# A change to a kernel

A Trainium2 kernel in Tile. Each change is traced through the code before it is run; then its result is given, and at the end why.

## The inputs

From the reference program:

~~~python
D_MODEL = 1024
BATCH = 1
SEQ = 512
DEPTH = 1
SSM_HEADS = 16
SSM_HEAD_DIM = 64
SSM_WIDTH = SSM_HEADS * SSM_HEAD_DIM
SSM_GROUPS = 2
SSM_STATE = 128
CONV_WIDTH = 4
CHUNK = 128
CONV_DIM = SSM_WIDTH + 2 * SSM_GROUPS * SSM_STATE
ATT_HEADS = 16
ATT_HEAD_DIM = 64
ATT_WIDTH = ATT_HEADS * ATT_HEAD_DIM
Q_BLOCK = 128
MIX_WIDTH = SSM_WIDTH + ATT_WIDTH
D_FF = 4 * D_MODEL
SPLITS = [SSM_WIDTH,
          SSM_WIDTH + CONV_DIM,
          SSM_WIDTH + CONV_DIM + SSM_HEADS,
          SSM_WIDTH + CONV_DIM + SSM_HEADS + ATT_WIDTH,
          SSM_WIDTH + CONV_DIM + SSM_HEADS + 2 * ATT_WIDTH,
          SSM_WIDTH + CONV_DIM + SSM_HEADS + 3 * ATT_WIDTH]
IN_COLS = SPLITS[-1] + ATT_HEADS
DEEPNORM_ALPHA = (2.0 * DEPTH) ** 0.25
DEEPNORM_BETA = (8.0 * DEPTH) ** -0.25
LN_EPS = 1e-5
RMS_EPS = 1e-5
HEAD_DIM = 64
N_Q_HEADS = 8
N_KV_HEADS = 2
Q_REP = N_Q_HEADS // N_KV_HEADS
ATTN_WIDTH = N_Q_HEADS * HEAD_DIM
KV_WIDTH = N_KV_HEADS * HEAD_DIM
WINDOW = 128
def setup_inputs(seed=0):
    out = dict(first_inputs(seed))
    for name, value in second_inputs(seed + 1).items():
        if name != "x":
            out[name + "_2"] = value
    return out
def setup_inputs(seed=0):
    import zlib
    import numpy as np
    out = dict(_drawn_inputs(seed))
    spreads = {}
    factors = {'conv_b': 6.241,
     'ln1_b': 2.981,
     'ln2_b': 3.117,
     'b_in_2': 3.012,
     'sinks_2': 50.595,
     'ln_v_g_2': 5.92,
     'ln_v_b_2': 25.869,
     'b_spatial_2': 4.199,
     'b_router_2': 3.664,
     'b_gate_2': 8.0,
     'b_up_2': 8.0,
     'b_down_2': 6.376,
     'ln2_b_2': 2.851,
     'b_out_2': 2.905}
    for name, (base, spread) in spreads.items():
        noise = np.random.default_rng([zlib.crc32(name.encode()), seed]).standard_normal(out[name].shape)
        drawn = base * np.exp(spread * noise) if base else spread * noise
        out[name] = __import__('jax').numpy.asarray(drawn.astype(out[name].dtype))
    for name, factor in factors.items():
        out[name] = (out[name] * factor).astype(out[name].dtype)
    return out
~~~

## The kernel

This version passes the check below. Parts that the changes do not touch are left out, as marked.

~~~python
import math
from contextlib import ExitStack
import numpy as np
import concourse.bass as bass
import concourse.tile as tile
from concourse import mybir
from concourse.masks import make_identity
from concourse._compat import with_exitstack
F32 = mybir.dt.float32
F32R = mybir.dt.float32r
BF16 = mybir.dt.bfloat16
I32 = mybir.dt.int32
U32 = mybir.dt.uint32
AF = mybir.ActivationFunctionType
OP = mybir.AluOpType
AX = mybir.AxisListType
PSUM = bass.MemoryType.PSUM
DRAM = bass.MemoryType.DRAM
P = 128
T = 512
D = 1024
# ... lines 22 to 25 left out
E = 32
# ... lines 27 to 39 left out
def tile_kernel(ctx, tc, I, out, dbg=None):
    nc = tc.nc
    dve, act, pool, pe, sp = nc.vector, nc.scalar, nc.gpsimd, nc.tensor, nc.sync
    def dump(name, ap, idx=None):
        if dbg and name in dbg:
            d = dbg[name] if idx is None else dbg[name][idx]
            sp.dma_start(d, ap)
    const = ctx.enter_context(tc.tile_pool(name="const", bufs=1))
    dram = ctx.enter_context(tc.tile_pool(name="dram", bufs=1, space=DRAM))
    early = ExitStack()
    wring = early.enter_context(tc.tile_pool(name="wring", bufs=1))
    keep = early.enter_context(tc.tile_pool(name="keep", bufs=1))
    cols = const.tile([P, NCOL], F32, name="cols")
    sp.dma_start(cols, I["cols"])
    def col(name, j=0, parts=P):
        o, w = COLS[name]
        return cols[:parts, o + j:o + j + 1]
    ident = const.tile([P, P], F32, name="ident")
    make_identity(nc, ident)
    ones = const.tile([P, P], F32, name="ones")
    dve.memset(ones, 1.0)
    epsc = const.tile([P, 1], F32, name="epsc")
    dve.memset(epsc, EPS)
    iota_e = const.tile([P, E], F32, name="iota_e")
# ... lines 64 to 69 stand in the diff
    pool.memset(strict, 1.0)
    pool.affine_select(strict, strict, pattern=[[1, P]], compare_op=OP.is_gt, fill=0.0, base=0,
                       channel_multiplier=-1)
    onesb = const.tile([P, P], BF16, name="onesb")
    pool.memset(onesb, 1.0)
    mod = const.tile([P, 48], F32, name="mod")
    modp = const.tile([P, 48], F32, name="modp")
    fcol = const.tile([P, 16], F32, name="fcol")
    ysr = [keep.tile([P, T + 4], F32, name=f"ys{j}") for j in range(8)]
    ys = [t[:, 4:] for t in ysr]
    def load_w(src, shape=(8, P)):
        w = wring.tile([P, *shape], F32, name="wraw", tag="wraw", bufs=3)
        sp.dma_start(w, src)
        return w
    def split_w(w, shape=(8, P)):
        h = wring.tile([P, *shape], F32R, name="wh", tag="wh", bufs=2)
        l = wring.tile([P, *shape], F32R, name="wl", tag="wl", bufs=2)
        act.copy(h, w)
# ... lines 88 to 90 left out
        pe.matmul(ps, wh, xh, start=first, stop=False)
        pe.matmul(ps, wh, xl, start=False, stop=False)
        pe.matmul(ps, wl, xh, start=False, stop=last)
# ... lines 94 to 108 left out
    def mix(a_, b_, nb):
        live = [a_, b_]
        while live:
            for g, n in ((a_, 1), (b_, nb)):
# ... lines 113 to 120 left out
    def proj(src, ps, xh, xl, rate=0, gen=None, at=()):
        wh, wl = split_w(load_w(src))
        n = len(xh)
        for k in range(n):
            mm3(ps, wh[:, k], wl[:, k], xh[k], xl[k], k == 0, k == n - 1)
            pump(rate)
            if k in at:
# ... lines 128 to 131 left out
    def row_bcast(ps, cl):
        for c in range(4):
            pe.transpose(ps[:, c * P:(c + 1) * P], cl[:, c:c + 1].to_broadcast([P, P]), ident)
    def rms_rstd(pool_, bankf, acc, dst):
        ps = bankf("prms")
        col_sums(ps, 0, acc)
        c4 = pool_.tile([P, 4], F32, name="rmsc", tag="rmsc", bufs=2)
        act.activation(c4, ps[:, :4], AF.Sqrt, bias=epsc, scale=1.0 / D)
        dve.reciprocal(c4, c4)
        yield
        ps = bankf("prms")
        row_bcast(ps, c4)
        act.copy(dst, ps)
    class Norm:
# ... lines 146 to 150 left out
        def add(self, j, r):
# ... lines 152 to 164 left out
        def finish(self):
            ps = self.bank("pns")
            col_sums(ps, 0, self.S)
            col_sums(ps, 4, self.Q)
            c = self.pool.tile([P, 12], F32, name="nc")
            dve.tensor_scalar(c[:, :8], ps[:, :8], 1.0 / D, None, op0=OP.mult)
            dve.tensor_mul(c[:, 8:], c[:, :4], c[:, :4])
            dve.tensor_sub(c[:, 4:8], c[:, 4:8], c[:, 8:])
            act.activation(c[:, 4:8], c[:, 4:8], AF.Sqrt, bias=epsc)
            dve.reciprocal(c[:, 4:8], c[:, 4:8])
            dve.scalar_tensor_tensor(c[:, 8:], c[:, :4], -1.0, c[:, 4:8], op0=OP.mult, op1=OP.mult)
            self.r, self.m = self.bank("pnr"), self.bank("pnm")
            row_bcast(self.r, c[:, 4:8])
            row_bcast(self.m, c[:, 8:])
# ... lines 179 to 204 left out
    with tc.tile_pool(name="pa0", bufs=1) as pa:
# ... lines 206 to 219 left out
    pool.affine_select(upper, upper, pattern=[[1, P]], compare_op=OP.is_ge, fill=0.0, base=0, channel_multiplier=-1)
    cmask = bcp.tile([P, P], F32, name="cmask")
    dve.memset(cmask, 0.0)
    pool.affine_select(cmask, cmask, pattern=[[1, P]], compare_op=OP.is_ge, fill=NEG, base=0, channel_multiplier=-1)
# ... lines 224 to 246 left out
        ps = bank("pz")
# ... lines 248 to 251 left out
    pf = pf_ctx.enter_context(tc.tile_pool(name="pf", bufs=1, reuse_waits="tile"))
    ND = 34
    def dt_chain(pd):
        def small(name, w=128):
# ... lines 256 to 266 left out
        act.activation(e_, e_, AF.Exp, scale=-1.0)
# ... lines 268 to 307 left out
        rows = pf.tile([32, T], F32, name="rows", tag="u_t")
# ... lines 309 to 312 left out
    def conv(j, raw, last=False):
# ... lines 314 to 317 left out
        for w in range(1, 4):
            dst = raw[:, 4:] if w == 3 else t
# ... lines 320 to 339 left out
        ps = bank("pbc")
# ... lines 341 to 345 left out
    def fox_s(j, b):
# ... lines 347 to 355 left out
        for qb in range(4):
# ... lines 357 to 362 left out
            mx = pf.tile([P, 4], F32, name="mx", tag="mx", bufs=8)
# ... lines 364 to 366 left out
            dve.tensor_tensor_reduce(out=pr[:, qb * P:], in0=ps[:, qb * P:nk], in1=cumd[:, qb], scale=1.0,
                                     scalar=mx[:, 0:1] if qb else NEG, op0=OP.subtract, op1=OP.max,
                                     accum_out=mx[:, 1:2])
# ... lines 370 to 397 left out
        for kb in range(1, 4):
# ... lines 399 to 460 left out
    px = px_ctx.enter_context(tc.tile_pool(name="px", bufs=1, reuse_waits="tile"))
# ... lines 462 to 466 left out
    def ssm_prep():
# ... lines 468 to 490 left out
        for c in range(4):
            xes = []
            for hf in range(2):
# ... lines 494 to 500 left out
                if c < 3:
                    xe = px.tile([P, 512], F32, name="xe", tag="csb", bufs=4)
# ... lines 503 to 563 left out
    pr2 = ctx.enter_context(tc.tile_pool(name="pr2", bufs=1, side="right", reuse_waits="tile"))
    def big(name, i):
        return pr2.tile([P, D], F32, name=name, tag=f"big{i}")
# ... lines 567 to 577 left out
    t2 = [t2b[i // 2][:, (i % 2) * T:(i % 2 + 1) * T] for i in range(8)]
    for ob in range(8):
        ps = bank("pb_")
# ... lines 581 to 588 left out
    with tc.tile_pool(name="p2", bufs=1, reuse_waits="tile") as p2:
# ... lines 590 to 621 left out
    with tc.tile_pool(name="pfi", bufs=1, reuse_waits="tile") as pfi:
# ... lines 623 to 646 left out
    with tc.tile_pool(name="pfo", bufs=1, reuse_waits="tile") as pfo:
        def ff_k(k):
            fh = pfo.tile([P, T], F32R, name="fh", tag="fh", bufs=5)
            fl = pfo.tile([P, T], F32R, name="fl", tag="fl", bufs=5)
# ... lines 651 to 658 left out
        for g in range(2):
            pso = [bank("pfo") for _ in range(4)]
            held = []
            for kk in range(16):
                wh, wl = split_w(load_w(I["w_fo"][g, kk], shape=(2, 512)), shape=(2, 512))
                for k2 in range(2):
                    k = 2 * kk + k2
                    held.append((k, wh[:, k2], wl[:, k2], *ff_k(k)))
                    if k < 28:
                        held_k, wh_, wl_, fh, fl = held.pop()
# ... lines 669 to 680 left out
    sb = pm_ctx.enter_context(tc.tile_pool(name="p4", bufs=1, reuse_waits="tile"))
    pin_ctx = ExitStack()
    pin = pin_ctx.enter_context(tc.tile_pool(name="pin", bufs=1, reuse_waits="tile"))
    m2 = sb.tile([P, 2, 2 * P], F32, name="m2")
    dve.memset(m2, 0.0)
    pool.affine_select(m2[:, :, :P], m2[:, :, :P], pattern=[[0, 2], [1, P]], compare_op=OP.is_gt, fill=NEG, base=0,
                       channel_multiplier=-1)
    pool.affine_select(m2[:, :, P:], m2[:, :, P:], pattern=[[0, 2], [-1, P]], compare_op=OP.is_ge, fill=NEG, base=0,
                       channel_multiplier=1)
# ... lines 690 to 697 left out
        ln12.append(pr2.tile([P, D], F32, name="ln12", tag="wada", bufs=2))
        sp.dma_start(ln12[i][:, None, :], I["ln12"][i:i + 1].partition_broadcast(P))
    iota_pt = pr2.tile([P, 1], F32, name="iota_pt")
    dve.tensor_scalar(iota_pt, iota_p, float(T), None, op0=OP.add)
# ... lines 702 to 706 left out
    selr = pr2.tile([P, E], F32R, name="selr")
# ... lines 708 to 712 left out
    bgu = const.tile([P, D], F32R, name="bgu", tag="csil")
# ... lines 714 to 724 left out
    pool.affine_select(wsp, wsp, pattern=[[0, 8], [1, P]], compare_op=OP.is_ge, fill=0.0, base=0,
                       channel_multiplier=-1)
# ... lines 727 to 759 left out
        for hf in range(2):
# ... lines 761 to 768 left out
        ps = bank("pvt2")
# ... lines 770 to 773 left out
    def att_s(j, b, n0, box):
        kv, h = j // 2, 2 * j + b
        r = slice(b * 64, b * 64 + 64)
        ps = bank("ps2")
        pr = pin.tile([P, 2, 2 * P], F32, name="pr2", tag="pr2", bufs=3)
# ... lines 779 to 789 left out
        for i in range(2):
            sl = slice(max(i * 2 * P, o0), (i + 1) * 2 * P)
# ... lines 792 to 802 left out
    def att_v(j, b, n0, box, yp):
# ... lines 804 to 809 left out
        pt = pin.tile([P, 4, P], F32, name="pt2", tag="pt2", bufs=2)
        act.copy(pt[:, o0 // P:], pst[:, o0:].rearrange("p (c n) -> p c n", n=P))
        yield
        for i in range(2):
            n = n0 + i
            for kk in range(2 if n else 1):
                kb = n - kk
                pe.matmul(yp[r, n * P:(n + 1) * P], vt2[:, kb, kv * 64:kv * 64 + 64],
                          pt[:, 2 * i + 1 - kk], start=kk == 0, stop=kk == 1 or n == 0)
        yield
    def att_all():
        items = [(j, b, n0) for j in range(4) for b in range(2) for n0 in (0, 2)]
        box, yps = [], {}
        for i in range(len(items) + 2):
            if i < len(items):
                att_s(*items[i], box)
                yield
            if i >= 2:
# ... lines 828 to 830 left out
                yield from att_v(j, b, n0, box, yps[j])
                if b == 1 and n0 == 2:
                    act.copy(mix_h(j), yps[j])
                    dve.tensor_sub(mixL[j], yps[j], mixH[j].bitcast(F32))
                    dump("att2", mixH[j].bitcast(F32), j)
    def gate_j(j):
        ps = bank("pgt")
        for c in range(4):
            pe.transpose(ps[:, c * P:(c + 1) * P], gel[j][:, c * P:(c + 1) * P], ident)
# ... lines 840 to 843 left out
        dve.tensor_reduce(gs[:, 0], ps8, axis=AX.X, op=OP.add)
        dve.tensor_scalar(gs[:, 0], gs[:, 0], 1.0 / 64, None, op0=OP.mult)
        dve.tensor_sub(gx, ps8, gs[:, 0].unsqueeze(2).to_broadcast([P, 8, 64]))
        act.square(gq, gx)
        yield
        dve.tensor_reduce(gs[:, 1], gq, axis=AX.X, op=OP.add)
        act.activation(gs[:, 1], gs[:, 1], AF.Sqrt, bias=epsc, scale=1.0 / 64)
        dve.reciprocal(gs[:, 1], gs[:, 1])
        yield
        dve.tensor_mul(gx, gx, gs[:, 1].unsqueeze(2).to_broadcast([P, 8, 64]))
        gx4 = gx.rearrange("p (c a) d -> p c (a d)", c=4)
        dve.tensor_mul(gx4, gx4, lnv[:, 0:1, j * P:(j + 1) * P].to_broadcast([P, 4, P]))
        dve.tensor_add(gx4, gx4, lnv[:, 1:2, j * P:(j + 1) * P].to_broadcast([P, 4, P]))
        yield
        yield
        ps = bank("psg")
# ... lines 860 to 866 left out
        dve.tensor_add(o.rearrange("p (c n) -> p c n", c=4), ps.rearrange("p (c n) -> p c n", c=4),
                       bsp[:, j:j + 1].to_broadcast([P, 4, P]))
# ... lines 869 to 871 left out
    for i in range(8):
        ps = bank("pj2")
        proj(I["w_in2"][i], ps, x2H, x2L, 1)
        if i < 2:
            act.activation(qt2[2 + i], ps, AF.Identity, bias=bq[:, 2 + i:3 + i], scale=0.125)
        elif i < 4:
            act.activation(gel[i], ps, AF.Gelu_apprx_tanh, bias=col("b_in2", 10 + i))
        else:
            act.activation(ug[i - 4], ps, AF.Gelu_apprx_tanh, bias=col("b_in2", 2 + i))
    drain()
    for j in range(4):
        dve.tensor_mul(sg_[j], sg_[j], ug[j])
        dump("sgu", sg_[j], j)
        act.copy(mix_h(4 + j), sg_[j])
        dve.tensor_sub(mixL[4 + j], sg_[j], mixH[4 + j].bitcast(F32))
    pin_ctx.close()
    pm_ctx.close()
    NR1, NR = 11, 14
# ... lines 890 to 896 stand in the diff
                yield name, e, kk
        for i in range(E + 1):
            if i < E:
                yield from mat("w_gate", i)
                yield from mat("w_up", i)
            if i > 0:
                yield from mat("w_down", i - 1)
    regs = {}
    raw_it = raw_order()
    ring = list(range(NR))
    def raw_tile():
        ring.append(ring.pop(0))
        return (er1 if ring[-1] < NR1 else sb).tile([P, 2, D], F32, name="eraw", tag=f"eraw{ring[-1]}")
    def raw_dma(raw, name, e, kk, late=False):
        last = e == E - 1
        if e >= PRE:
            if e not in regs:
                regs[e] = sp.value_load(permi[0:1, e:e + 1], min_val=0, max_val=E - 1)
            e = regs[e]
        src = I[name][bass.ds(e, 1), kk * 256:(kk + 1) * 256, :]
        src = src.rearrange("a (k p) f -> p (a k) f", p=P)
        if late:
            tc.keep_in_program_order(pool.dma_start(raw, src))
        else:
            halves = 2 if (name, kk) == ("w_down", 3) and last else 1
            for q in range(halves):
                ks = slice(2 * q // halves, 2 * (q + 1) // halves)
                sp.dma_start(raw[:, ks], src[:, ks])
    def top_up(n, late=False):
        while len(raws) < n:
            item = next(raw_it, None)
            if item is None:
                return
            raw = raw_tile()
            raw_dma(raw, *item, late)
            raws.append(raw)
    hd = dram.tile([T, D], F32, name="hd")
    accd = dram.tile([T + P, D], F32, name="accd")
    pso = [[bank("po2") for hf in range(2)] for c in range(4)]
    def out2_res(c):
        for hf in range(2):
            for k in range(4):
                pe.matmul(pso[c][hf][:, k * P:(k + 1) * P], x2[4 * hf + k][:, c * P:(c + 1) * P], ident,
                          start=False, stop=False, skip_group_check=True)
    def out2(k, c, w):
        tk = slice(c * P, (c + 1) * P)
        for hf in range(2):
            s_ = slice(hf * 512, (hf + 1) * 512)
            for i, (a_, b_) in enumerate(((mixH, w[0]), (mixL, w[0]), (mixH, w[1]))):
                pe.matmul(pso[c][hf], a_[k][:, tk], b_[:, s_], start=k == 0 and i == 0, stop=k == 7 and i == 2,
                          skip_group_check=True)
    wo = {}
    for k in range(8):
        wo[k] = split_w(load_w(I["w_o2r"][k], shape=(D,)), shape=(D,))
# ... lines 951 to 958 left out
    def out2_end(c):
        for k in (6, 7):
            out2(k, c, wo[k])
    NV = 6
    top = sm.tile([P, 4, 8], F32, name="top")
    tix = sm.tile([P, 4, 8], U32, name="tix")
    tif = sm.tile([P, 4, 4], F32, name="tif")
    lg = sm.tile([P, 4, E], F32, name="lg")
# ... lines 967 to 974 stand in the diff
    def ln3_stats(c):
        bs = sm.tile([P, 2, 6], F32, name="bs", tag="bs", bufs=2)
        mv = mvs[c]
        for hf in range(2):
            dve.bn_stats(bs[:, hf], pso[c][hf])
        dve.bn_aggr(mv[:, :2], bs)
        act.activation(mv[:, 1:2], mv[:, 1:2], AF.Sqrt, bias=epsc)
        dve.reciprocal(mv[:, 1:2], mv[:, 1:2])
        dve.scalar_tensor_tensor(mv[:, 2:3], mv[:, 0:1], -1.0, mv[:, 1:2], op0=OP.mult, op1=OP.mult)
    def ln3(c):
        mv = mvs[c]
        ht[c] = big("ht", c)
        for hf in range(2):
            s_ = slice(hf * 512, (hf + 1) * 512)
            h_ = ht[c][:, s_]
            if c < 2:
                act.activation(h_, pso[c][hf], AF.Identity, bias=mv[:, 2:3], scale=mv[:, 1:2])
                dve.tensor_mul(h_, h_, ln12[0][:, s_])
                pool.tensor_add(h_, h_, ln12[1][:, s_])
            else:
                dve.scalar_tensor_tensor(h_, pso[c][hf], mv[:, 0:1], ln12[0][:, s_], op0=OP.subtract, op1=OP.mult)
                dve.scalar_tensor_tensor(h_, h_, mv[:, 1:2], ln12[1][:, s_], op0=OP.mult, op1=OP.add)
        sp.dma_start(hd[c * P:(c + 1) * P, :], ht[c])
        dump("h2", ht[c], c)
    def route(c):
        hTc = sm.tile([P, 8, P], F32, name="hTc", tag="up" if c % 2 else "gt")
        for q in range(2):
            ps = bank("pht")
            for k in range(4):
                kk = 4 * q + k
                pe.transpose(ps[:, k * P:(k + 1) * P], ht[c][:, kk * P:(kk + 1) * P], ident)
            act.copy(hTc[:, 4 * q:4 * q + 4], ps.rearrange("p (k n) -> p k n", k=4))
        ps = bank("plg")
# ... lines 1008 to 1013 left out
        dve.tensor_tensor(oh[:, 4 * c:4 * c + 4], iota_e[:, None, :].to_broadcast([P, 4, E]),
                          tif[:, c].unsqueeze(2).to_broadcast([P, 4, E]), op=OP.is_equal)
        dve.tensor_reduce(sel[:, c], oh[:, 4 * c:4 * c + 4].rearrange("p k e -> p e k"), axis=AX.X, op=OP.add)
# ... lines 1017 to 1027 left out
    sb = ctx.enter_context(tc.tile_pool(name="t2", bufs=1, reuse_waits="tile"))
# ... lines 1029 to 1036 left out
    ps = bank("ppos")
    for c in range(4):
        for i in range(c + 1):
            pe.matmul(ps[:, c * E:(c + 1) * E], strict if i == c else onesb, selb[:, i], start=i == 0, stop=i == c)
    for i in range(4):
        pe.matmul(ps[:, 4 * E:5 * E], onesb, selb[:, i], start=i == 0, stop=i == 3)
    dve.scalar_tensor_tensor(posm, ps[:, :4 * E].rearrange("p (c e) -> p c e", c=4), 1.0, sel, op0=OP.add, op1=OP.mult)
    dve.tensor_copy(cnt, ps[:, 4 * E:5 * E])
    pps.close()
    pg = ctx.enter_context(tc.tile_pool(name="t2ps", bufs=1, space=PSUM, reuse_waits="tile"))
# ... lines 1047 to 1053 stand in the diff
        dve.tensor_add(t[:, 0], pv[:, :, 0], pv[:, :, 1])
# ... lines 1055 to 1083 stand in the diff
            src_ = src[:, :, lo:hi] if q == 0 else d_
# ... lines 1085 to 1115 stand in the diff
        l = sb.tile([P, D], F32R, name="el", tag="el", bufs=4)
        act.copy(h, raw_k)
        (pool if ns[0] < 4 else dve).tensor_sub(l, raw_k, h.bitcast(F32))
        ns[0] += 1
        return h, l
    want, cap, lent = [0], [NR], []
    def ring_slot(i, shape, dtype=F32):
        return (er1 if i < NR1 else sb).tile(shape, dtype, name="lent", tag=f"eraw{i}")
    def ring_tile(shape, dtype=F32):
# ... lines 1125 to 1129 left out
    def ring_k(k):
        if k % 2 == 0:
            box["raw"] = raws.pop(0)
        yield box["raw"][:, k % 2]
        if k % 2:
            if want[0]:
                want[0] -= 1
                cap[0] -= 1
                lent.append(ring.pop(0))
            top_up(cap[0])
    def loop_k(name, er):
        box["raw"] = []
        def load():
            raw = ring_tile([P, 2, D])
            kk = box["n"]
            box["n"] += 1
            src = I[name][bass.ds(er, 1), kk * 256:(kk + 1) * 256, :]
            sp.dma_start(raw, src.rearrange("a (k p) f -> p (a k) f", p=P))
            box["raw"].append(raw)
        def get(k):
            if k == 0:
                box["n"] = 0
            if k % 2 == 0:
                load()
            yield box["raw"][-1][:, k % 2]
        return get
    def expert_mm(xs, pss, bias=None, sel_=None, mid=None, get=ring_k):
        if bias is not None:
            r = slice(64 * bias, 64 * bias + 64)
            for ps in pss:
                for hf in range(2):
                    pe.matmul(ps[:, hf], sel_[r].to_broadcast([64, P]), bgu[r, hf * 512:(hf + 1) * 512],
                              start=True, stop=False)
        for k in range(8):
            for go in (mid or {}).get(k, ()):
                go()
            for raw in get(k):
                h, l = split_k(raw)
            for (xh, xl), ps in zip(xs, pss):
                for hf in range(2):
                    s_ = slice(hf * 512, (hf + 1) * 512)
# ... lines 1171 to 1179 stand in the diff
        h, l = [operand(tag + n) for n in "HL"] if isinstance(tag, str) else tag
        n = 8 // cuts
        for q in range(cuts):
            ks = slice(q * n, (q + 1) * n)
            for k in range(q * n, (q + 1) * n):
                pe.transpose(ps[:, k], src[:, k * P:(k + 1) * P], ident)
# ... lines 1186 to 1197 stand in the diff
    def epi_gate(pG, g=None):
        g = sm.tile([P, D], F32, name="gt", tag="gt") if g is None else g
        dve.tensor_scalar(g, pG.rearrange("p a b -> p (a b)"), 7.0, None, op0=OP.min)
        act.activation(g, g, AF.Silu, scale=1.702)
        return g
    def epi_up(pU, g, u_=None):
        u_ = sm.tile([P, D], F32, name="up", tag="up") if u_ is None else u_
# ... lines 1205 to 1211 stand in the diff
            ny[0] += 1
# ... lines 1213 to 1228 stand in the diff
            dve.tensor_copy(pb[:, :d_], pa[:, :d_])
            dve.tensor_add(pb[:, d_:], pa[:, d_:], pa[:, :NB - d_])
            pa = pb
# ... lines 1232 to 1244 stand in the diff
            mt = sm.tile([P, NQ, NB], F32, name="mt", tag="gt")
            dve.tensor_tensor(mt, it16[:, q0:q0 + NQ].unsqueeze(2).to_broadcast([P, NQ, NB]),
                              rk[:, None, :].to_broadcast([P, NQ, NB]), op=OP.is_equal)
            for q in range(2):
                m_ = sm.tile([P, NQ, NB], F32, name="mt2", tag="up")
                dve.tensor_mul(m_, mt, codes[:, q:q + 1].to_broadcast([P, NQ, NB]))
                dve.tensor_reduce(tbl[:, q, q0:q0 + NQ], m_, axis=AX.X, op=OP.add)
        tbi = sb.tile([P, 2, NI], I32, name="tbi")
# ... lines 1253 to 1262 stand in the diff
        me = sb.tile([P, E], F32, name="me")
# ... lines 1264 to 1270 stand in the diff
        tw = sb.tile([P, 4, NV], BF16, name="tw")
        dve.tensor_copy(tw[:, :, 0:3], tv[:, :, 0, 0:3])
        gd = sb.tile([P, 4], F32, name="gd")
        dve.tensor_copy(gd, pe4[:, 1])
        for q in range(3):
            dve.tensor_copy(tw[:, :, 3 + q], gd)
            if q < 2:
                dve.tensor_sub(gd, gd, tw[:, :, 3 + q])
        oh = onehot(pe4[:, 0])
        ps = pg.tile([P, NV], F32, name="pidx2", tag="pt", bufs=1)
        for c in range(4):
            pe.matmul(ps, oh[:, c], tw[:, c], start=c == 0, stop=c == 3)
        slot_tok(ps[:, None, 0:3], 1, ig, is_)
        slot_gate(ps[:, None, 3:6], 1, gc)
        dve.tensor_scalar(se, rowe, eb[:, 0:1], None, op0=OP.is_equal)
# ... lines 1286 to 1288 left out
    def block(er, cl):
        prepare(cl, ixB[:, 0:1], ixB[:, 1:2], gcB, seB)
        xg = sm.tile([P, D], F32, name="xgB", tag="gt")
        xgather(ixB[:, 0:1], xg)
        x = transposed(xg, "A")
        pG = psum2("G")
        expert_mm([x], [pG], 0, seB, get=loop_k("w_gate", er))
        gs_ = epi_gate(pG)
        pU = psum2("U")
        expert_mm([x], [pU], 1, seB, get=loop_k("w_up", er))
        hid = epi_up(pU, gs_)
        h = transposed(hid, "B", 1.0 / 1.702)
        pD = psum2("D")
        expert_mm([h], [pD], get=loop_k("w_down", er))
        finish(pD, gcB, ixB[:, 1:2], sm.tile([P, D], F32, name="yB", tag="gt"))
    box = {}
    psg_ = pg.tile([P, 2, 2, 3], F32, name="pidx", tag="pt", bufs=1)
    ohs = [onehot(posm[:, :, e]) for e in range(2)]
# ... lines 1307 to 1309 left out
    slot_tok(psg_[:, 0], 2, idxg[:, 0:2], idxs[:, 0:2])
    xg_ = xg_of(0)
    box["xg"] = xg_of(1)
    for c in range(5):
        tc.keep_in_program_order(pool.dma_start(accd[c * P:(c + 1) * P, :], ht[c % 4]))
# ... lines 1315 to 1317 left out
    dve.tensor_sub(gx_, top[:, :, :4], top[:, :, 0:1].to_broadcast([P, 4, 4]))
    act.activation(gx_, gx_, AF.Exp)
    dve.tensor_reduce(gsum, gx_, axis=AX.X, op=OP.add)
    dve.tensor_scalar(gsum, gsum, ALPHA, None, op0=OP.mult)
    dve.reciprocal(gsum, gsum)
    dve.tensor_mul(gx_, gx_, gsum.unsqueeze(2).to_broadcast([P, 4, 4]))
    ohg = sm.tile([P, 16, E], F32, name="ohg", tag="gt")
    dve.tensor_mul(ohg, oh, gx_.rearrange("p c k -> p (c k)").unsqueeze(2).to_broadcast([P, 16, E]))
    dve.tensor_reduce(gates, ohg.rearrange("p (c k) e -> p c e k", c=4), axis=AX.X, op=OP.add)
    split_gates(0, PRE, gates)
    psg_ = pg.tile([P, 2, 3], F32, name="pidx", tag="D", bufs=1)
    for e in range(2):
        for c in range(4):
            pe.matmul(psg_[:, e], ohs[e][:, c], tv[:, c, e, 3:6], start=c == 0, stop=c == 3)
    slot_gate(psg_, 2, gsl[:, 0:2])
    box["x"] = transposed(xg_, "A", cuts=4)
# ... lines 1334 to 1346 stand in the diff
        box["W"] = ring_slot(lent[1], [P, 2, D])
        xgather(idxg[:, E:], box["W"][:, 0])
    def two_x():
        box["x2"] = transposed(box["W"][:, 0], (box["C"][:, 0], box["C"][:, 1]))
    def two_h():
        box["h2"] = transposed(box["W"][:, 1], (box["C"][:, 0], box["C"][:, 1]), 1.0 / 1.702)
        give_back(lent[1])
    gT = sb.tile([3 * E, T], F32R, name="gT")
    u_ = None
    for e in range(E):
        x, two = [box["x"]], e == PS
        pG = [psum2("G")]
        if two:
            x.append(box["x2"])
            pG.append(psum2("U"))
        if e == PS - 4:
            at = sb.tile([P, 4], F32, name="at2")
            dve.tensor_scalar(at, posP[:, :, PS], float(P), None, op0=OP.subtract)
            idx_group(PS, 1, at, E)
            want[0] = 2
        if e == PS - 2:
# ... lines 1368 to 1381 stand in the diff
            tbl, tbi, niv = table()
        elif e == 24 + 1:
            ps = pg.tile([P, 512], F32, name="pgT", tag="pt", bufs=1)
            g3 = sm.tile([P, 4, 3, E], F32, name="g3", tag="gt")
            dve.tensor_copy(g3, gates.unsqueeze(2).to_broadcast([P, 4, 3, E]))
            for c in range(4):
                pe.transpose(ps[:3 * E, c * P:(c + 1) * P], g3[:, c].rearrange("p a e -> p (a e)"), ident)
            act.copy(gT, ps[:3 * E])
            r = slice(2 * E, 3 * E)
            dve.tensor_sub(gT[r], ps[r], gT[r].bitcast(F32))
        if e == E - 3:
            want[0] = 3
        elif e == E - 2:
            b0, bdn, lnr = (ring_slot(lent.pop(), sh, d_) for sh, d_ in
                            (([3 * E, D], F32), ([3 * E, D], F32R), ([P, 2, D], F32)))
            for q in range(3):
                sp.dma_start(b0[q * E:(q + 1) * E], I["b_down"])
            act.copy(bdn, b0)
            r = slice(E, 2 * E)
# ... lines 1401 to 1412 stand in the diff
            h, pD = [box["h"]], [psum2("D")]
# ... lines 1414 to 1424 stand in the diff
        u_ = nu
    pD = psum2("D")
    expert_mm([box["h"]], [pD])
    gcol = gsl[:, E - 1:E]
    tokf = sb.tile([P, 1], F32, name="tokf")
    dve.tensor_copy(tokf, idxs[:, E - 1:E])
    iot = sm.tile([P, T], F32, name="iot", tag="gt")
    pool.iota(iot, pattern=[[1, T]], base=0, channel_multiplier=0, allow_small_or_imprecise_dtypes=True)
    S = ring_tile([P, T], F32R)
    dve.tensor_scalar(S, iot, tokf, None, op0=OP.is_equal)
    rs = [ring_tile([P, D]) for c in range(4)]
    yh, yl = [ring_tile([P, 2, 512], F32R) for i in range(2)]
    for hf in range(2):
        act.mul(yh[:, hf], pD[:, hf], gcol)
        dve.scalar_tensor_tensor(yl[:, hf], pD[:, hf], gcol, yh[:, hf].bitcast(F32), op0=OP.mult, op1=OP.subtract)
    epsa = sb.tile([P, 1], F32, name="epsa")
    dve.memset(epsa, EPS / ALPHA ** 2)
    def last_norm():
        for c in range(4):
            sp.dma_start(rs[c], accd[c * P:(c + 1) * P, :])
        for c in range(4):
            tk = slice(c * P, (c + 1) * P)
            ps = psum2(("G", "U", "pt", "D")[c])
            for hf in range(2):
                s_ = slice(hf * 512, (hf + 1) * 512)
                pe.matmul(ps[:, hf], gT[:, tk], bdn[:, s_], start=True, stop=False)
                pe.matmul(ps[:, hf], ident, rs[c][:, s_], start=False, stop=False)
                pe.matmul(ps[:, hf], S[:, tk], yh[:, hf], start=False, stop=False)
                pe.matmul(ps[:, hf], S[:, tk], yl[:, hf], start=False, stop=True)
            bs = sm.tile([P, 2, 6], F32, name="bs", tag="bs", bufs=2)
            mv = mvs[c]
            for hf in range(2):
                dve.bn_stats(bs[:, hf], ps[:, hf])
            dve.bn_aggr(mv[:, :2], bs)
            act.activation(mv[:, 1:2], mv[:, 1:2], AF.Sqrt, bias=epsa)
            dve.reciprocal(mv[:, 1:2], mv[:, 1:2])
            dve.scalar_tensor_tensor(mv[:, 2:3], mv[:, 0:1], -1.0, mv[:, 1:2], op0=OP.mult, op1=OP.mult)
            for hf in range(2):
                s_ = slice(hf * 512, (hf + 1) * 512)
                r = rs[c][:, s_]
                act.activation(r, ps[:, hf], AF.Identity, bias=mv[:, 2:3], scale=mv[:, 1:2])
# ... lines 1466 to 1472 left out
    n_items = nc.values_load(niv[0:1, 0:1], min_val=0, max_val=NI)
    ring[:] = ring[:NR - 10]
    with tc.For_i(0, n_items, 1) as it:
        er = sp.value_load(tbi[0:1, 0, bass.ds(it, 1)], min_val=0, max_val=E - 1)
        block(er, bass.ds(it, 1))
        is_last = nc.values_load(tbi[0:1, 1, bass.ds(it, 1)], min_val=0, max_val=1)
        with tc.For_i(0, is_last, 1) as it2:
            last_norm()
def host(inputs):
    A = {k: np.asarray(v) for k, v in inputs.items()}
    c = np.ascontiguousarray
    r = {}
    x = A["x"][0]
    r["xT"] = c(x.T.reshape(8, P, T).transpose(1, 0, 2))
    r["c"] = c(A["c"])
    r["w_ada"] = c(A["w_ada"][0].T.reshape(48, P, D))
    w_in = A["w_in"][0]
    def blocks(w, kc=8):
        return c(w.reshape(kc, P, -1, P).transpose(2, 1, 0, 3))
# ... lines 1492 to 1558 left out
~~~

## The check

Each version is built for the chip and then run in the instruction-level simulator with its race detector on. The run must end, and the outputs must be finite and agree with the reference within bounds. A version can fail by a data race, a semaphore race, a deadlock, NaN or inf, wrong values, a read of memory that it has not written, or a refusal by the build. The simulator fills memory that was never written with NaN and refuses most reads of bytes that still belong to an earlier tile. Tile gives a tile its slot at its first write; tiles of one tag take their slots in the order in which the code first writes them, while other ready work may be reordered; a deadlock over slots is found when the kernel is built. The race detector takes semaphore waits and drains, with what follows from them, as order. Queue order serves between TensorE's matmuls and transposes, except in the row-tile case below; on another engine it does not order a compute instruction's write after an earlier compute instruction's read, whatever the distance. It also counts as data races, when nothing orders them, two engines on one PSUM bank and 32-partition quadrant, reads included; two matmuls from different row tiles of one tiling mode into one bank and quadrant; and two Pool instructions in which different Q7 cores both read or both write the same 16 partitions, the cores being counted from each operand's start partition. A wait on an engine's compute instruction covers its earlier compute instructions. Most reads of SBUF or PSUM bytes last written under another tensor's name are refused, padding included.

## Change 1, to the kernel above

~~~diff
--- before.py
+++ after.py
@@ -64,6 +64,8 @@
     pool.iota(iota_e, pattern=[[1, E]], base=0, channel_multiplier=0, allow_small_or_imprecise_dtypes=True)
     iota_r = const.tile([P, P], BF16, name="iota_r")
     pool.iota(iota_r, pattern=[[1, P]], base=1, channel_multiplier=0, allow_small_or_imprecise_dtypes=True)
+    iota_r2 = const.tile([P, P], BF16, name="iota_r2")
+    pool.iota(iota_r2, pattern=[[0, 2], [1, 64]], base=1, channel_multiplier=0, allow_small_or_imprecise_dtypes=True)
     iota_p = const.tile([P, 1], F32, name="iota_p")
     pool.iota(iota_p, pattern=[[0, 1]], base=0, channel_multiplier=1, allow_small_or_imprecise_dtypes=True)
     strict = const.tile([P, P], BF16, name="strict")
@@ -890,7 +892,8 @@
     er1 = ctx.enter_context(tc.tile_pool(name="er1", bufs=1, side="right", reuse_waits="tile"))
     sm = ctx.enter_context(tc.tile_pool(name="t2s", bufs=1, side="right", reuse_waits="tile"))
     raws = []
-    PRE, PS = 4, 18
+    PRE, PS, NL = 4, 17, 14
+    small = [e >= PRE and e % 2 == 0 for e in range(E)]
     def raw_order():
         def mat(name, e):
             for kk in range(4):
@@ -967,8 +970,8 @@
     oh = sm.tile([P, 16, E], BF16, name="oh")
     sel = sm.tile([P, 4, E], F32, name="sel")
     selb = sm.tile([P, 4, E], BF16, name="selb")
-    posm = sm.tile([P, 4, E], F32, name="posm")
-    gates = sm.tile([P, 4, E], F32, name="gates")
+    posg = sm.tile([P, 4, 2, E], F32, name="posg")
+    posm, gates = posg[:, :, 0], posg[:, :, 1]
     cnt = sm.tile([P, E], F32, name="cnt")
     ht = [None] * 4
     mvs = [sm.tile([P, 3], F32, name=f"mv{c}") for c in range(4)]
@@ -1047,7 +1050,9 @@
     idxg = sb.tile([P, E + 1], I32, name="idxg")
     idxs = sb.tile([P, E + 1], I32, name="idxs")
     gsl = sb.tile([P, E + 1], F32, name="gsl")
-    def slot_tok(ps, n, ig, is_):
+    hfc = sb.tile([P, 1], F32, name="hfc")
+    dve.tensor_scalar(hfc, iota_p, 64.0, None, op0=OP.is_ge)
+    def slot_tok(ps, n, ig, is_, halves=()):
         pv = sb.tile([P, n, 3], F32, name="pvi", tag=f"pvi{n}", bufs=2)
         t = sb.tile([P, 3, n], F32, name="tmpi", tag=f"tmpi{n}", bufs=2)
         dve.tensor_copy(pv, ps)
@@ -1055,29 +1060,48 @@
         dve.tensor_copy(ig, t[:, 0])
         dve.tensor_scalar(t[:, 2], pv[:, :, 2], -1.0, 1.0, op0=OP.mult, op1=OP.add)
         dve.scalar_tensor_tensor(is_, t[:, 2], iota_pt, t[:, 0], op0=OP.mult, op1=OP.add)
+        for i in halves:
+            dve.scalar_tensor_tensor(t[:, 1, i:i + 1], t[:, 2, i:i + 1], iota_pt, t[:, 0, i:i + 1], op0=OP.mult,
+                                     op1=OP.add)
+            dve.scalar_tensor_tensor(is_[:, i:i + 1], t[:, 1, i:i + 1], 2.0, hfc, op0=OP.mult, op1=OP.add)
     def slot_gate(ps, n, gc):
         pv = sb.tile([P, n, 3], F32, name="pvg", tag=f"pvg{n}", bufs=2)
         dve.tensor_copy(pv, ps)
         dve.tensor_add(gc, pv[:, :, 0], pv[:, :, 1])
         dve.tensor_add(gc, gc, pv[:, :, 2])
-    def onehot(at):
+    def onehot(at, rows=None):
         oh = sb.tile([P, 4, P], BF16, name="ohr", tag="ohr", bufs=2)
         for c in range(4):
-            dve.tensor_scalar(oh[:, c], iota_r, at[:, c:c + 1], None, op0=OP.is_equal)
+            dve.tensor_scalar(oh[:, c], iota_r if rows is None else rows, at[:, c:c + 1], None, op0=OP.is_equal)
         return oh
     def idx_group(g0, n, at=None, to=None):
         ps = pg.tile([P, n, NV], F32, name="pidx", tag="pt", bufs=1)
         for e in range(g0, g0 + n):
-            oh = onehot((posm if e < PRE else posP)[:, :, e] if at is None else at)
+            oh = onehot((posm if e < PRE else posP)[:, :, e] if at is None else at, iota_r2 if small[e] else None)
             for c in range(4):
                 pe.matmul(ps[:, e - g0], oh[:, c], tv[:, c, e], start=c == 0, stop=c == 3)
         sl = slice(g0, g0 + n) if to is None else slice(to, to + 1)
-        slot_tok(ps[:, :, 0:3], n, idxg[:, sl], idxs[:, sl])
+        slot_tok(ps[:, :, 0:3], n, idxg[:, sl], idxs[:, sl], [i for i in range(n) if small[g0 + i]])
         slot_gate(ps[:, :, 3:6], n, gsl[:, sl])
-    posP = sb.tile([P, 4, E], F32, name="posP")
+    posP = sb.tile([P, 4, E], F32, name="posP", tag="posP")
     selP = sb.tile([P, E], F32R, name="selP")
     permi = sb.tile([P, E], I32, name="permi")
-    mx = sb.tile([P, E], F32, name="mx")
+    permf = sb.tile([P, 2, E], F32, name="permf")
+    rks = sb.tile([P, E], F32, name="rks")
+    rowe = sb.tile([P, 1], F32, name="rowe")
+    for q in range(4):
+        pool.iota(rowe[q * E:(q + 1) * E], pattern=[[0, 1]], base=0, channel_multiplier=1,
+                  allow_small_or_imprecise_dtypes=True)
+    pool.iota(rks[:, :PRE], pattern=[[1, PRE]], base=0, channel_multiplier=0, allow_small_or_imprecise_dtypes=True)
+    rk2 = rks[:, PRE:].rearrange("p (i j) -> p i j", j=2)
+    nb = (PS - PRE + 1) // 2
+    for o_, n_, j_, base, step in ((0, nb, 1, PRE + nb - 1, -1), (nb, NL - nb, 1, PRE + nb, 1), (0, NL, 0, PRE + NL, 1)):
+        pool.iota(rk2[:, o_:o_ + n_, j_], pattern=[[step, n_]], base=base, channel_multiplier=0,
+                  allow_small_or_imprecise_dtypes=True)
+    caps = sb.tile([P, E], F32, name="caps")
+    pool.memset(caps, float(P))
+    pool.memset(caps[:, PRE:].rearrange("p (i j) -> p i j", j=2)[:, :, 0], 64.0)
+    pool.memset(caps[:, PS:PS + 1], 2.0 * P)
     def split_gates(lo, hi, src):
         d_ = sm.tile([P, 4, E], F32, name="gd3", tag="up")[:, :, lo:hi]
         for q in range(3):
@@ -1085,31 +1109,38 @@
             dve.tensor_copy(tv[:, :, lo:hi, 3 + q], src_)
             if q < 2:
                 dve.tensor_sub(d_, src_, tv[:, :, lo:hi, 3 + q])
-    def exchange():
-        w = sm.tile([P, 16, E], F32, name="xw", tag="gt")
-        perm, keep, xe, t, gatP = w[:, 0], w[:, 1], w[:, 2], w[:, 4:8], w[:, 8:12]
-        dve.tensor_scalar(perm, cnt, float(P), -1024.0, op0=OP.is_gt, op1=OP.mult)
-        dve.tensor_add(perm, perm, iota_e)
-        dve.tensor_reduce(xe[:, 0:1], perm[:, PRE:], axis=AX.X, op=OP.min)
-        dve.tensor_scalar(xe[:, 1:2], xe[:, 0:1], 0.0, None, op0=OP.is_lt)
-        dve.scalar_tensor_tensor(xe[:, 0:1], xe[:, 0:1], 1024.0 - PS, xe[:, 1:2], op0=OP.add, op1=OP.mult)
-        dve.tensor_scalar(xe[:, 0:1], xe[:, 0:1], float(PS), None, op0=OP.add)
-        dve.tensor_scalar(mx, iota_e, xe[:, 0:1], None, op0=OP.is_equal)
-        dve.tensor_scalar(keep, mx, -1.0, 1.0, op0=OP.mult, op1=OP.add)
-        dve.tensor_mul(perm, iota_e, keep)
-        dve.scalar_tensor_tensor(perm, mx, float(PS), perm, op0=OP.mult, op1=OP.add)
-        dve.tensor_copy(perm[:, PS:PS + 1], xe[:, 0:1])
-        dve.tensor_copy(permi, perm)
-        dve.tensor_scalar(selP, perm, rowe, None, op0=OP.is_equal)
-        mb, kb = (m_[:, None, :].to_broadcast([P, 4, E]) for m_ in (mx, keep))
-        for src, dst in ((posm, posP), (gates, gatP)):
-            dve.tensor_mul(t, src, mb)
-            dve.tensor_reduce(xe[:, 4:8], t, axis=AX.X, op=OP.add)
-            dve.tensor_mul(t, src[:, :, PS:PS + 1].to_broadcast([P, 4, E]), mb)
-            dve.tensor_mul(dst, src, kb)
-            dve.tensor_add(dst, dst, t)
-            dve.tensor_copy(dst[:, :, PS], xe[:, 4:8])
+    def ranks():
+        w = sm.tile([P, 4, E], F32, name="xw", tag="gt")
+        key, t, kc = w[:, 0], w[:, 1], w[:, 2]
+        dve.scalar_tensor_tensor(key, cnt, 64.0, iota_e, op0=OP.mult, op1=OP.subtract)
+        dve.tensor_scalar(key[:, :PRE], iota_e[:, :PRE], -1.0, 1e6, op0=OP.mult, op1=OP.add)
+        for i, src in enumerate((key, cnt)):
+            dve.scalar_tensor_tensor(t, src, 1.0, selr.bitcast(F32), op0=OP.mult, op1=OP.mult, accum_out=kc[:, i:i + 1])
+        dve.tensor_copy(cntc, kc[:, 1:2])
+        dve.tensor_scalar(t, key, kc[:, 0:1], None, op0=OP.is_gt)
+        dve.tensor_reduce(kc[:, 2:3], t, axis=AX.X, op=OP.add)
+        dve.tensor_scalar(selP, rks, kc[:, 2:3], None, op0=OP.is_equal)
+        ps = pg.tile([2 * E, T], F32, name="ppgT", tag="pt", bufs=1)
+        box["posgT"] = posgT = sm.tile([2 * E, T], F32, name="posgT", tag="up")
+        for c in range(4):
+            pe.transpose(ps[:, c * P:(c + 1) * P], posg[:, c].rearrange("p a e -> p (a e)"), ident)
+        act.copy(posgT, ps)
+    def places():
+        gatP = sm.tile([P, 4, E], F32, name="gatP", tag="gt")
+        sf, posgT = selP.bitcast(F32), box["posgT"]
+        ps = pg.tile([P, 5, 2, E], F32, name="pposP", tag="pt", bufs=1)
+        for i, src in enumerate((rowe, cntc)):
+            pe.matmul(ps[:, 4, i], src[:E].to_broadcast([E, P]), sf[:E], start=True, stop=True)
+        for c in range(4):
+            for i in range(2):
+                r = slice(i * E, (i + 1) * E)
+                pe.matmul(ps[:, c, i], posgT[r, c * P:(c + 1) * P], sf[r], start=True, stop=True)
+        dve.tensor_copy(permf, ps[:, 4])
+        dve.tensor_copy(permi, permf[:, 0])
+        dve.tensor_copy(posP, ps[:, :4, 0])
+        dve.tensor_copy(gatP, ps[:, :4, 1])
         split_gates(PRE, E, gatP)
+    cntc = sb.tile([P, 1], F32, name="cntc")
     ns = [0]
     def split_k(raw_k):
         h = sb.tile([P, D], F32R, name="eh", tag="eh", bufs=4)
@@ -1171,9 +1202,22 @@
                     pe.matmul(ps[:, hf], xh[:, k], h[:, s_], start=k == 0 and bias is None, stop=False)
                     pe.matmul(ps[:, hf], xl[:, k], h[:, s_], start=False, stop=False)
                     pe.matmul(ps[:, hf], xh[:, k], l[:, s_], start=False, stop=k == 7)
-    places = {"AH": (sb, "AH"), "AL": (sb, "AL"), "BH": (pr2, "big2"), "BL": (pr2, "big3")}
+    def expert_mm64(x, ps, bias=None, sel_=None, mid=None):
+        for hf in range(2):
+            if bias is not None:
+                r = slice(64 * bias, 64 * bias + 64)
+                pe.matmul(ps[hf * 64:(hf + 1) * 64, 0], sel_[r].to_broadcast([64, 64]),
+                          bgu[r, hf * 512:(hf + 1) * 512], start=True, stop=False)
+        for k in range(8):
+            for go in (mid or {}).get(k, ()):
+                go()
+            for raw in ring_k(k):
+                for hf in range(2):
+                    pe.matmul(ps[hf * 64:(hf + 1) * 64, 0], x[:, k], raw[:, hf * 512:(hf + 1) * 512],
+                              start=k == 0 and bias is None, stop=k == 7)
+    places_ = {"AH": (sb, "AH"), "AL": (sb, "AL"), "BH": (pr2, "big2"), "BL": (pr2, "big3")}
     def operand(name):
-        pool_, tag = places[name]
+        pool_, tag = places_[name]
         return pool_.tile([P, 8, P], F32R, name=name, tag=tag)
     def transposed(src, tag, scale=1.0, cuts=1):
         ps = pg.tile([P, 8, P], F32, name="pt_", tag="pt", bufs=1)
@@ -1186,12 +1230,30 @@
             act.mul(h[:, ks], ps[:, ks], scale)
             dve.scalar_tensor_tensor(l[:, ks], ps[:, ks], scale, h[:, ks].bitcast(F32), op0=OP.mult, op1=OP.subtract)
         return h, l
+    def whole(tag):
+        pool_, t = places_[tag + "H"]
+        return pool_.tile([P, 8, 64], F32, name=tag + "W", tag=t)
+    def x_small(xg, tag):
+        ps = pg.tile([P, 8, 64], F32, name="pt_", tag="pt", bufs=1)
+        o = whole(tag)
+        for k in range(8):
+            pe.transpose(ps[:, k], xg[:64, k * P:(k + 1) * P], ident[:64, :64])
+        act.copy(o, ps)
+        return o
+    def h_small(u_, tag, scale):
+        ps = pg.tile([P, 4, 2, 64], F32, name="pt_", tag="pt", bufs=1)
+        o = whole(tag)
+        for k in range(4):
+            pe.transpose(ps[:, k].rearrange("p b n -> p (b n)"), u_[:, k * P:(k + 1) * P], ident)
+        act.mul(o.rearrange("p (b j) n -> p j b n", b=2), ps, scale)
+        return o
     def xgather(gi, xg):
         pool.indirect_dma_start(out=xg, out_offset=None, in_=hd[:, :],
                                 in_offset=bass.IndirectOffsetOnAxis(ap=gi, axis=0))
     def xg_of(e):
         xg = pr2.tile([P, D], F32, name="xg", tag="wada", bufs=2)
-        xgather(idxg[:, e:e + 1], xg)
+        n = 64 if small[e] else P
+        xgather(idxg[:n, e:e + 1], xg[:n])
         return xg
     def psum2(tag):
         return pg.tile([P, 2, 512], F32, name="ps_" + tag, tag=tag, bufs=1)
@@ -1205,7 +1267,24 @@
         dve.tensor_scalar(u_, pU.rearrange("p a b -> p (a b)"), 7.0, -7.0, op0=OP.min, op1=OP.max)
         dve.scalar_tensor_tensor(u_, u_, 1.0, g, op0=OP.add, op1=OP.mult)
         return u_
+    def epi_gate64(pG):
+        g = sm.tile([P, D], F32, name="gt", tag="gt")[:, :512]
+        dve.tensor_scalar(g, pG[:, 0], 7.0, None, op0=OP.min)
+        act.activation(g, g, AF.Silu, scale=1.702)
+        return g
+    def epi_up64(pU, g):
+        u_ = sm.tile([P, D], F32, name="up", tag="up")[:, :512]
+        dve.tensor_scalar(u_, pU[:, 0], 7.0, -7.0, op0=OP.min, op1=OP.max)
+        dve.scalar_tensor_tensor(u_, u_, 1.0, g, op0=OP.add, op1=OP.mult)
+        return u_
     ny = [0]
+    accd2 = accd[:, :].rearrange("t (a d) -> (t a) d", a=2)
+    def finish64(pD, gcol, si):
+        y = big("yo", ny[0] % 2)[:, :512]
+        ny[0] += 1
+        act.mul(y, pD[:, 0], gcol)
+        pool.indirect_dma_start(out=accd2, out_offset=bass.IndirectOffsetOnAxis(ap=si, axis=0),
+                                in_=y, in_offset=None, compute_op=OP.add)
     def finish(pD, gcol, si, y=None):
         if y is None:
             y = big("yo", ny[0] % 2)
@@ -1213,16 +1292,17 @@
         act.mul(y, pD.rearrange("p a b -> p (a b)"), gcol)
         pool.indirect_dma_start(out=accd[:, :], out_offset=bass.IndirectOffsetOnAxis(ap=si, axis=0),
                                 in_=y, in_offset=None, compute_op=OP.add)
-    NI = 16
+    NI = 24
     def table():
-        NB = 3 * E
-        fl = sb.tile([P, NB], F32, name="fl")
-        for b in range(3):
-            dve.tensor_scalar(fl[:, b * E:(b + 1) * E], cnt, float((b + 1) * P), None, op0=OP.is_gt)
-        dve.tensor_sub(mx, fl[:, :E], mx)
-        dve.tensor_scalar(fl[:, :E], mx, 0.0, None, op0=OP.max)
-        pa = sb.tile([P, NB], F32, name="pfa")
-        dve.tensor_copy(pa, fl)
+        NB = 4 * E
+        fl = sb.tile([P, NB], F32, name="fl", tag="posP")
+        codes = sb.tile([P, 2, NB], F32, name="codes")
+        for b in range(4):
+            o_ = slice(b * E, (b + 1) * E)
+            dve.tensor_copy(codes[:, 0, o_], permf[:, 0])
+            dve.tensor_scalar(codes[:, 1, o_], caps, float(b * P), None, op0=OP.add)
+            dve.tensor_tensor(fl[:, o_], permf[:, 1], codes[:, 1, o_], op=OP.is_gt)
+        pa = fl
         d_ = 1
         while d_ < NB:
             pb = sb.tile([P, NB], F32, name="pfb", tag="pfb", bufs=2)
@@ -1232,13 +1312,10 @@
             d_ *= 2
         niv = sb.tile([P, 1], I32, name="niv")
         dve.tensor_copy(niv, pa[:, NB - 1:NB])
-        rk = sb.tile([P, NB], F32, name="rk")
+        rk = fl
         dve.tensor_mul(rk, pa, fl)
         it16 = sb.tile([P, NI], F32, name="it16")
         pool.iota(it16, pattern=[[1, NI]], base=1, channel_multiplier=0, allow_small_or_imprecise_dtypes=True)
-        codes = sb.tile([P, 2, NB], F32, name="codes")
-        pool.iota(codes[:, 0], pattern=[[0, 3], [1, E]], base=0, channel_multiplier=0, allow_small_or_imprecise_dtypes=True)
-        pool.iota(codes[:, 1], pattern=[[P, 3], [0, E]], base=P, channel_multiplier=0, allow_small_or_imprecise_dtypes=True)
         tbl = sb.tile([P, 2, NI], F32, name="tbl")
         NQ = 8
         for q0 in range(0, NI, NQ):
@@ -1253,10 +1330,6 @@
         dve.tensor_copy(tbi[:, 0], tbl[:, 0])
         dve.tensor_scalar(tbi[:, 1], it16, pa[:, NB - 1:NB], None, op0=OP.is_equal)
         return tbl, tbi, niv
-    rowe = sb.tile([P, 1], F32, name="rowe")
-    for q in range(4):
-        pool.iota(rowe[q * E:(q + 1) * E], pattern=[[0, 1]], base=0, channel_multiplier=1,
-                  allow_small_or_imprecise_dtypes=True)
     def prepare(cl, ig, is_, gc, se):
         eb = sb.tile([P, 2], F32, name="eb")
         dve.tensor_copy(eb, tbl[:, :, cl].rearrange("p a b -> p (a b)"))
@@ -1264,7 +1337,7 @@
         dve.tensor_scalar(me, iota_e, eb[:, 0:1], None, op0=OP.is_equal)
         pe4 = sb.tile([P, 2, 4], F32, name="pe4")
         for q, src in enumerate((posm, gates)):
-            m_ = sb.tile([P, 4, E], F32, name="mpe")
+            m_ = sm.tile([P, 4, E], F32, name="mpe", tag="up")
             dve.tensor_mul(m_, src, me[:, None, :].to_broadcast([P, 4, E]))
             dve.tensor_reduce(pe4[:, q], m_, axis=AX.X, op=OP.add)
         dve.tensor_scalar(pe4[:, 0], pe4[:, 0], eb[:, 1:2], None, op0=OP.subtract)
@@ -1334,13 +1407,13 @@
     top_up(NR)
     def next_x(e, tag):
         def go():
-            box["x"] = transposed(box["xg"], tag)
+            box["x"] = x_small(box["xg"], tag) if small[e + 1] else transposed(box["xg"], tag)
             if e + 2 < E:
                 box["xg"] = xg_of(e + 2)
         return go
-    def next_h(u_, tag):
+    def next_h(u_, tag, e):
         def go():
-            box["h"] = transposed(u_, tag, 1.0 / 1.702)
+            box["h"] = (h_small if small[e] else transposed)(u_, tag, 1.0 / 1.702)
         return go
     def two_gather():
         box["C"] = ring_slot(lent[0], [P, 2, 8, P], F32R)
@@ -1368,14 +1441,17 @@
             two_gather()
         mid = {}
         if e:
-            mid[1] = [next_h(u_, "A")]
+            mid[1] = [next_h(u_, "A", e - 1)]
         if e == PS + 1:
             mid[3] = [two_h]
         sel_ = (selr if e < PRE else selP)[:, e:e + 1]
-        expert_mm(x, pG, 0, sel_, mid)
+        if small[e]:
+            expert_mm64(x[0], pG[0], 0, sel_, mid)
+        else:
+            expert_mm(x, pG, 0, sel_, mid)
         if e == 0:
             idx_group(2, 2)
-            exchange()
+            ranks()
         elif e <= 14:
             idx_group(2 + 2 * e, 2)
         elif e == 24:
@@ -1401,12 +1477,17 @@
             dve.tensor_sub(bdn[r], b0[r], bdn[r].bitcast(F32))
             for i in range(2):
                 sp.dma_start(lnr[:, i:i + 1, :], I["ln22"][i:i + 1].partition_broadcast(P))
-        gs_ = [epi_gate(pG[0])]
+        gs_ = [(epi_gate64 if small[e] else epi_gate)(pG[0])]
         if two:
             gs_.append(epi_gate(pG[1], box["W"][:, 0]))
         pU = [psum2("G"), psum2("U")] if two else [psum2("U")]
-        expert_mm(x, pU, 1, sel_, None if e else {4: [next_x(0, "B")]})
-        nu = epi_up(pU[0], gs_[0])
+        if small[e]:
+            expert_mm64(x[0], pU[0], 1, sel_)
+        else:
+            expert_mm(x, pU, 1, sel_, None if e else {4: [next_x(0, "B")]})
+        if e == 0:
+            places()
+        nu = (epi_up64 if small[e] else epi_up)(pU[0], gs_[0])
         if two:
             epi_up(pU[1], gs_[1], box["W"][:, 1])
         if e:
@@ -1414,11 +1495,15 @@
             if e == PS + 1:
                 h.append(box["h2"])
                 pD.append(psum2("G"))
-            mid = {4: [next_x(e, "B")]} if e + 1 < E else {5: [next_h(nu, "B")]}
+            mid = {4: [next_x(e, "B")]} if e + 1 < E else {5: [next_h(nu, "B", e)]}
             if e == PS - 1:
                 mid[6] = [two_x]
-            expert_mm(h, pD, mid=mid)
-            finish(pD[0], gsl[:, e - 1:e], idxs[:, e - 1:e])
+            if small[e - 1]:
+                expert_mm64(h[0], pD[0], mid=mid)
+                finish64(pD[0], gsl[:, e - 1:e], idxs[:, e - 1:e])
+            else:
+                expert_mm(h, pD, mid=mid)
+                finish(pD[0], gsl[:, e - 1:e], idxs[:, e - 1:e])
             if e == PS + 1:
                 finish(pD[1], gsl[:, E:], idxs[:, E:])
                 give_back(lent[0])
~~~

### Trace

1. The hunks in order.
   - Constants: adds `iota_r2` (BF16 [P,P], pattern 2x64, from 1).
   - Plan: `PS` becomes 17, `NL` is 14, `small` is true for even e from 4.
   - `posm` and `gates` become views of `posg`.
   - Slot code: `hfc`, `halves` and `rows` give half-row indices.
   - `posP` gains a tag; `permf`, `rks`, `rowe` and `caps` are set up early.
   - `exchange()` is replaced by `ranks()` (sm tags "gt" and "up", PSUM "pt") and `places()` (sm "gt", PSUM "pt", then `split_gates` with sm "up").
   - 64-row path: `expert_mm64`, `x_small`, `h_small`, `epi_gate64`, `epi_up64`, `finish64`.
   - `table()` has 4E entries and `fl` in tag "posP"; `mpe` moves to sm "up".
   - Main loop: `ranks()` replaces `exchange()`; `places()` is called between `epi_gate` and `epi_up` at e == 0.

2. Do the rank tables cover 0..31 once? `nb` = (17-4+1)//2 = 7. Columns 0..3 hold 0..3. Odd offsets take 10 down to 4 for seven entries, then 11..17 for seven. Even offsets take 18..31. Column 17 has i=6, j=1, so rank 4, the largest non-prefix expert. `caps` gives 64 to even columns from 4, 256 to 17 and 128 to the others. All 32 ranks occur exactly once.

3. Are the operands of `ranks()` legal? `posg[:, c]` flattens to [P,64]; its transpose fills `ps[0:64, 128 columns]`, four times, one bank. `posgT` [64,512] F32 is written whole by `act.copy(posgT, ps)`. `cntc` is created before the call runs, and `kc` columns 0, 1 and 2 are each written before they are read. `xw` in "gt" is last read by the `selP` instruction, so nothing holds "gt" when `ranks()` ends. `posgT` now holds "up".

4. Who holds "gt" and "up" when `places()` runs? `sm` is opened with `bufs=1`, and neither tag overrides it, so each tag has one slot. For e = 0 the code order is:
   - `ranks()`: first write of `xw` ("gt"), first write of `posgT` ("up").
   - `gs_ = [(... epi_gate)(pG[0])]`: `g = sm.tile([P, D], F32, name="gt", tag="gt")`, first written by the min, then by Silu.
   - the up matmuls of expert 0.
   - `places()`: `gatP = sm.tile([P, 4, E], ..., tag="gt")`, first written by `dve.tensor_copy(gatP, ps[:, :4, 1])`; then `split_gates(PRE, E, gatP)`, whose `d_` ("gd3", tag "up") is first written by `dve.tensor_sub(d_, src_, tv...)` with `src_` taken from `gatP`.
   - `epi_up(pU[0], gs_[0])`: `u_` ("up") first written by the clamp, then `scalar_tensor_tensor(u_, u_, 1.0, g, ...)` reads `g`.

5. Can `gatP` get its slot? It needs `g` released. The last reader of `g` is the second instruction of `epi_up`, which is after `places()` in the code.

6. Could that reader be moved ahead as other ready work? It reads `u_`, whose first write needs the "up" slot. Tiles of one tag are first written in code order: `posgT`, then `gd3`, then `u_`. `gd3` is first written from `gatP`, so `gd3` waits for `gatP`. The circle is: `gatP` waits for `g` to be released; `g` waits for its read in `epi_up`; that read waits for `u_`; `u_` waits for `gd3`; `gd3` waits for `gatP`. No reordering breaks it.

7. Did the earlier version have the circle? `exchange()` took "gt" and `split_gates` took "up" before `epi_gate` was reached, so `g` was first written after both. At e = 0 both branch tests are static Python, so `places()` is always traced. Moving only this call creates the hold. Could an alternative destination for `g` exist? `epi_gate(pG[0])` passes no `g`, so it allocates "gt"; likewise `epi_up(pU[0], gs_[0])` allocates "up".

8. Does `reuse_waits="tile"` on `sm` add a slot? The printed lines show only a pool with `bufs=1`; a second live tile of one tag still needs a second slot.

9. A second fault in `places()`: `r = slice(i * E, (i + 1) * E)` takes rows 0..31, then 32..63. Both matmuls have K=32 and M=128, so they use row tiles 0 and 32 of one mode. `ps` is 5·2·32·4 = 1280 bytes, hence one bank, and both write all four quadrants. The Trainium skill's PSUM page states that different row tiles must not write one bank and quadrant together, and queue order does not serve there. This would be a race, but only in a simulator run.

10. Is `expert_mm64` the same kind of fault? Its two halves write partitions 0..63 and 64..127 of bank 0, so they are different column tiles and different quadrants. Per the same page, the `start=True` of one half clears only the quadrants it writes, so the other sum survives. The bias matmul has K=64 and the main ones K=128, different modes. Closed.

11. `h_small`: the transpose of `u_[:, k*128..]` gives partition = feature within the block and column = b·64+n. `o` index b·4+j matches feature block 4b+j, because half b holds features 512b onward. The layout agrees.

12. `finish64`: row index 2·token + half, where `hfc` is 1 on partitions 64 and above, on `accd2` of 512-wide rows. For padding rows `iota_pt` is 512+p, so 2·(512+p)+half is at most 1279, within 2·640 rows. In bounds.

13. `table()`: `fl` reuses "posP". The last reader of `posP` is `idx_group(30, 2)` at e = 14, and the table is built at e = 24. The scan runs d = 1..64, seven steps for NB = 128, so `pa` is no longer `fl` when `rk` overwrites it. `mt` is 8·128·4 = 4096 bytes, the size of `gt`. Nothing is held there: `u_` of e = 23 is read by `next_h` inside the gate matmuls, before `table()`.

14. Space in pool `sb` changes by small amounts and its total cannot be formed from the printed lines. No new operand on the traced path looks illegal.

15. Ranking: the slot circle at e = 0 exists on every schedule and is met at the build. The row-tile conflict would appear only in the simulation afterwards. The forecast is that the build reports a deadlock over the "gt" and "up" slots of `sm`.

Verdict before the run: it deadlocks (chance of passing: 3 in 100).

### Result

The version deadlocked.

~~~text
DeadlockException: Deadlock detected!
Tile ps_U_9576 (needed by I-9577, InstMatmult from kernel.py::1192) is waiting for a slot of tag 'U' of pool 't2ps' (bufs=1); all of that tag's slots are held by ps_U_9304.
Tile eraw_9637 (needed by I-9638, InstDMACopy from kernel.py::927) is waiting for a slot of tag 'eraw0' of pool 'er1' (bufs=1); all of that tag's slots are held by eraw_9181.
Tile eraw_9659 (needed by I-9660, InstDMACopy from kernel.py::927) is waiting for a slot of tag 'eraw1' of pool 'er1' (bufs=1); all of that tag's slots are held by eraw_9203.
Tile eraw_9685 (needed by I-9686, InstDMACopy from kernel.py::927) is waiting for a slot of tag 'eraw2' of pool 'er1' (bufs=1); all of that tag's slots are held by eraw_9225.
Tile eraw_9707 (needed by I-9708, InstDMACopy from kernel.py::927) is waiting for a slot of tag 'eraw3' of pool 'er1' (bufs=1); all of that tag's slots are held by eraw_9247.
Tile eraw_9746 (needed by I-9747, InstDMACopy from kernel.py::927) is waiting for a slot of tag 'eraw4' of pool 'er1' (bufs=1); all of that tag's slots are held by eraw_9321.
Tile eraw_9768 (needed by I-9769, InstDMACopy from kernel.py::927) is waiting for a slot of tag 'eraw5' of pool 'er1' (bufs=1); all of that tag's slots are held by eraw_9343.
Tile gatP_9412 (needed by I-9427, InstTensorCopy from kernel.py::1141) is waiting for a slot of tag 'gt' of pool 't2s' (bufs=1); all of that tag's slots are held by gt_9301.
Tile ohr_9886 (needed by I-9887, InstTensorScalarPtr from kernel.py::1075) is waiting for a slot of tag 'ohr' (without tag= or offset=, a tile's tag is its name) of pool 't2' (bufs=2); all of that tag's slots are held by ohr_9542, ohr_9551.
Tile ps_G_9781 (needed by I-9782, InstMatmult from kernel.py::1192) is waiting for a slot of tag 'G' of pool 't2ps' (bufs=1); all of that tag's slots are held by ps_G_9437.
[cut]
~~~

## Why change 1 failed

Another version passed the same check. Against the failing version (the hunks that bear on the fault; one other is left out):

~~~diff
--- before.py
+++ after.py
@@ -1126,20 +1126,18 @@
             pe.transpose(ps[:, c * P:(c + 1) * P], posg[:, c].rearrange("p a e -> p (a e)"), ident)
         act.copy(posgT, ps)
     def places():
-        gatP = sm.tile([P, 4, E], F32, name="gatP", tag="gt")
         sf, posgT = selP.bitcast(F32), box["posgT"]
-        ps = pg.tile([P, 5, 2, E], F32, name="pposP", tag="pt", bufs=1)
+        ps = pg.tile([P, 2, 16, E], F32, name="pposP", tag="pt", bufs=1)
         for i, src in enumerate((rowe, cntc)):
-            pe.matmul(ps[:, 4, i], src[:E].to_broadcast([E, P]), sf[:E], start=True, stop=True)
+            pe.matmul(ps[:, 0, 4 + i], src[:E].to_broadcast([E, P]), sf[:E], start=True, stop=True)
         for c in range(4):
             for i in range(2):
                 r = slice(i * E, (i + 1) * E)
-                pe.matmul(ps[:, c, i], posgT[r, c * P:(c + 1) * P], sf[r], start=True, stop=True)
-        dve.tensor_copy(permf, ps[:, 4])
+                pe.matmul(ps[:, i, c], posgT[r, c * P:(c + 1) * P], sf[r], start=True, stop=True)
+        dve.tensor_copy(permf, ps[:, 0, 4:6])
         dve.tensor_copy(permi, permf[:, 0])
-        dve.tensor_copy(posP, ps[:, :4, 0])
-        dve.tensor_copy(gatP, ps[:, :4, 1])
-        split_gates(PRE, E, gatP)
+        dve.tensor_copy(posP, ps[:, 0, :4])
+        split_gates(PRE, E, ps[:, 1, :4])
     cntc = sb.tile([P, 1], F32, name="cntc")
     ns = [0]
     def split_k(raw_k):
~~~

The message's line `gatP_9412` waits for tag 'gt' held by `gt_9301` names the fault. `sm` has `bufs=1`, so "gt" and "up" have one slot each.

At e = 0 `epi_gate` writes `g` into "gt"; its last reader is `scalar_tensor_tensor(u_, u_, 1.0, g, ...)` in `epi_up`. The change calls `places()` between the two:
- `dve.tensor_copy(gatP, ps[:, :4, 1])` needs "gt", so it waits for that reader.
- The reader needs `u_` in "up", whose turn comes after `gd3`.
- `gd3` is first written by `dve.tensor_sub(d_, src_, ...)` from `gatP`.

The circle closes. The message prints the `gatP` link; the "up" links come from the code. The `ps_U`, `ps_G`, `eraw` and `ohr` waits are likely downstream: for example, `epi_up` cannot read `ps_U_9304`.

In the earlier kernel `exchange()`, with its `split_gates`, ran before `epi_gate`, so "gt" was free.

The deciding rule is Tile's: a slot is taken at first write, in code order within a tag, and is freed after its tile's last access.

The repair deletes `gatP` and calls `split_gates(PRE, E, ps[:, 1, :4])`, so `gd3` is written from PSUM, releases "up", and `u_` and the reader follow. It cures the circle.

On a chip. The build stops while the instructions are being ordered, so no program exists and nothing reaches a chip.

The trace in hindsight. The forecast was right. Steps 4 to 6 decided it, and the message confirms the `gatP` link. 

The recounts hold: 1280 bytes for the old `pposP`, 4096 for `mt`, at most 1279 for the padded index, seven scan steps.

Step 9's second fault, row tiles 0 and 32 writing one bank, was not run in this version. The passing version lacks it: `[P, 2, 16, E]` is 2048 bytes per `i`, so each row tile has its own bank.

Step 10 closed the bias matmul without weighing its F32R operands. The passing version bitcasts them to F32, and no run shows whether that was needed. Steps 11 to 13 concern lines that the passing version keeps, and it passed the check. Step 14 rested on a total that is not printed.

To carry over. When a helper that takes scratch from single-slot tags is moved between the writer and the last reader of a tile in one of those tags, list the tags it first writes. Check whether the live tile's last reader also needs a tag that the helper takes first.
